# A change to a kernel

A Trainium2 kernel in raw Bass for eight cores. Each change is traced through the code before it is run; then its result is given, and at the end why.

## The inputs

From the reference program:

~~~python
D_MODEL = 1024
BATCH = 8
SEQ = 4096
DEPTH = 1
HEAD_DIM = 64
A_HEADS = 8
A_WIDTH = A_HEADS * HEAD_DIM
CHUNK = 128
B_HEADS = 8
B_KV_GROUPS = 2
B_HPG = B_HEADS // B_KV_GROUPS
B_WIDTH = B_HEADS * HEAD_DIM
KV_WIDTH = B_KV_GROUPS * HEAD_DIM
CMP_LEN = 32
CMP_STRIDE = 16
CMP_HIDDEN = 256
SEL_BLOCK = 64
SEL_TOPK = 16
WINDOW = 512
Q_BLOCK = 128
N_BUCKETS = 32
MAX_DISTANCE = 128
D_FF = 2816
MIX_WIDTH = A_WIDTH + B_WIDTH
SPLIT_WIDTHS = (2 * A_WIDTH, B_WIDTH, KV_WIDTH, KV_WIDTH, KV_WIDTH, KV_WIDTH, KV_WIDTH, KV_WIDTH, 3 * B_HEADS)
IN_COLS = sum(SPLIT_WIDTHS)
SPLIT_OFFSETS = tuple(int(v) for v in np.cumsum(SPLIT_WIDTHS)[:-1])
EPS = 1e-6
NEG = -1e30
FORCE = 1e6
SCALE = HEAD_DIM ** -0.5
def setup_inputs(seed: int = 0) -> dict:
    key = jax.random.key(seed)
    ks = jax.random.split(key, 32)
    nrm = lambda k, shape, s: jax.random.normal(k, shape, jnp.float32) * s
    gain = lambda k, shape: 1.0 + 0.05 * jax.random.normal(k, shape, jnp.float32)
    L = DEPTH
    return {
        "x": nrm(ks[0], (BATCH, SEQ, D_MODEL), 1.0),
        "ffn1_norm_g": gain(ks[1], (L, D_MODEL)),
        "ffn1_w_gate": nrm(ks[2], (L, D_MODEL, D_FF), D_MODEL ** -0.5),
        "ffn1_w_up": nrm(ks[3], (L, D_MODEL, D_FF), D_MODEL ** -0.5),
        "ffn1_w_down": nrm(ks[4], (L, D_FF, D_MODEL), D_FF ** -0.5),
        "mix_norm_g": gain(ks[5], (L, D_MODEL)),
        "w_in": nrm(ks[6], (L, D_MODEL, IN_COLS), D_MODEL ** -0.5),
        "gmlp_v_norm_g": gain(ks[7], (L, A_WIDTH)),
        "gmlp_w_s": nrm(ks[8], (L, A_HEADS, CHUNK, CHUNK), 0.5 * CHUNK ** -0.5),
        "gmlp_b_s": gain(ks[9], (L, A_HEADS, CHUNK)),
        "q_norm_g": gain(ks[10], (L, HEAD_DIM)),
        "k_norm_g": gain(ks[11], (L, 3, HEAD_DIM)),
        "cmp_pe": nrm(ks[12], (L, 2, CMP_LEN, HEAD_DIM), 0.1),
        "cmp_w1": nrm(ks[13], (L, 2, CMP_LEN * HEAD_DIM, CMP_HIDDEN), (CMP_LEN * HEAD_DIM) ** -0.5),
        "cmp_b1": nrm(ks[14], (L, 2, CMP_HIDDEN), 0.02),
        "cmp_w2": nrm(ks[15], (L, 2, CMP_HIDDEN, HEAD_DIM), CMP_HIDDEN ** -0.5),
        "cmp_b2": nrm(ks[16], (L, 2, HEAD_DIM), 0.02),
        "rel_bias": nrm(ks[17], (B_HEADS, N_BUCKETS), 0.5),
        "w_out": nrm(ks[18], (L, MIX_WIDTH, D_MODEL), MIX_WIDTH ** -0.5),
        "ffn2_norm_g": gain(ks[19], (L, D_MODEL)),
        "ffn2_w_gate": nrm(ks[20], (L, D_MODEL, D_FF), D_MODEL ** -0.5),
        "ffn2_w_up": nrm(ks[21], (L, D_MODEL, D_FF), D_MODEL ** -0.5),
        "ffn2_w_down": nrm(ks[22], (L, D_FF, D_MODEL), D_FF ** -0.5),
        "final_norm_g": gain(ks[23], (L, D_MODEL)),
    }
~~~

## The kernel

This version passes the check below. Parts that the changes do not touch are left out, as marked.

~~~python
import math
from contextlib import ExitStack
import numpy as np
import concourse.bass as bass
import concourse.mybir as mybir
from concourse.bass_utils import run_bass_kernel_spmd
F32 = mybir.dt.float32
BF16 = mybir.dt.bfloat16
AF = mybir.ActivationFunctionType
ALU = mybir.AluOpType
T = 4096
D = 1024
DFF = 2816
NF = 22
TB = 512
NBLK = T // TB
EPS = 1e-6
BIG = 30000.0
class Ev:
    counting = True
    def __init__(self, sem):
        self.sem = sem
        self.n = 0
        self.val = {}
    def up(self, *key, by=1):
        self.n += by
        if self.counting:
            self.val[key] = self.n
        assert self.val[key] == self.n
        return self.sem, by
    def dma(self, *key):
        return self.up(*key, by=16)
    def at(self, *key):
        return self.sem, 0 if self.counting else self.val[key]
    def all(self):
        return self.sem, 0 if self.counting else max(self.val.values())
class Queue:
    def __init__(self, eng):
        self.e = eng
        self.known = {}
    def wait_ge(self, sem, val):
        if self.known.get(sem.num, 0) < val:
            self.known[sem.num] = val
            self.e.wait_ge(sem, val)
class Count:
    def __getattr__(self, name):
        return lambda *a, **k: self
def _t5_bucket_np(d):
    n = np.maximum(d, 0)
    nf = np.maximum(n, 1).astype(np.float32)
    large = 16 + (np.log(nf / np.float32(16.0)) / np.float32(math.log(8.0)) * np.float32(16.0)).astype(np.int32)
    large = np.minimum(large, 31)
    return np.where(n < 16, n, large)
def _static_consts():
# ... lines 55 to 73 left out
    c["c_selmask"] = m[:, :, 0, :].reshape(8, 4, 128, 64).transpose(0, 2, 1, 3).copy()
    p = np.arange(128)[:, None]
    j = np.arange(128)[None, :]
    c["c_tw4"] = np.where(p > j, 0.0, -8.0 * BIG).astype(np.float32)
    s = np.arange(T)
    c["c_erows"] = (s[None, :] // 64 == np.arange(64)[:, None]).astype(np.float32)
    n = np.arange(256)[:, None]
    jb = np.arange(64)[None, :]
    ov = ((16 * n <= 64 * jb + 63) & (16 * n + 31 >= 64 * jb) & (n < 255)).astype(np.float32)
    one = (np.arange(256) < 255).astype(np.float32)[:, None]
    st = np.concatenate([one, ov[:, 1:]], axis=1)
    c["c_vcf_static"] = st.reshape(2, 128, 64).transpose(1, 0, 2).copy()
# ... lines 86 to 93 left out
    c["c_bd"] = bd
    c["c_tril"] = (np.arange(128)[:, None] <= np.arange(128)[None, :]).astype(np.float32)
    return c
def _prep_weights(inp):
    f = lambda a: np.ascontiguousarray(a, dtype=np.float32)
    w = {}
    for tag, pre in (("1", "ffn1"), ("2", "ffn2")):
        wg = inp[pre + "_w_gate"][0]
        wu = inp[pre + "_w_up"][0]
        wd = inp[pre + "_w_down"][0]
        w["wg" + tag] = f(wg.reshape(8, 128, NF, 128).transpose(2, 1, 0, 3))
        w["wu" + tag] = f(wu.reshape(8, 128, NF, 128).transpose(2, 1, 0, 3))
# ... lines 106 to 136 left out
COMPUTE = (
# ... lines 138 to 144 left out
NW = 10
DMAS = (
    ["csp", "cpl", "cer", "fst", "tabld", "selm", "wtv", "wtr", "ptv", "ptr", "wtvst", "wtrst"]
    + ["xld%d" % k for k in range(3)]
    + ["xlp%d" % k for k in range(3)]
    + ["xst%d" % k for k in range(3)]
    + ["W%d" % k for k in range(NW)]
    + ["pW%d" % k for k in range(NW)]
    + ["Wst%d" % k for k in range(NW)]
)
FFN_IN_X = {b: 2 * b + 2 for b in range(7)}
FFN_IN_X[7] = 13
FFN_IN_Z = {b: 2 * b + 1 for b in range(6)}
FFN_ORDER = [0]
for _b in range(NBLK):
    FFN_ORDER.append(FFN_IN_X[_b])
    if _b in FFN_IN_Z:
        FFN_ORDER.append(FFN_IN_Z[_b])
FFN_ORDER.append(15)
FFN_PLACE = {n: i for i, n in enumerate(FFN_ORDER)}
TM_BEFORE = {0: None, 15: 7}
TM_BEFORE.update({n: b for b, n in FFN_IN_X.items()})
TM_BEFORE.update({n: b + 1 for b, n in FFN_IN_Z.items()})
QK_COLS = [4, 5, 6, 7, 10, 11]
PJ_LAST = 3
def ncmp(b):
    n0 = 32 * b - 1 if b > 0 else 0
    return n0, 32 * b + 30 - n0 + 1
def vcf_tiles(b):
    n0, n = ncmp(b)
    return sorted({n0 // 128, (n0 + n - 1) // 128})
def cmp_tiles(c):
    return [0, 1] if c >= 16 else [0]
def win_tiles(c):
    return [kt for kt in range(c - 4, c + 1) if kt >= 0]
def sel_tiles(c):
    return [kt for kt in (c - 1, c) if kt >= 0] + list(range(0, c - 1))
def norm_steps(ni):
    return [("sq", ni, k) for k in range(8)] + [("ones", ni), ("ln", ni), ("rt", ni)] + [("hn", ni, k) for k in range(8)]
def ffn_groups(n, pre=None, mid=None, post=None):
    G = []
    for f in range(NF):
        for p in range(4):
            G.append((2, [("gate", n, f, p)]))
            if p == 1 and f:
                G[-1][1].append(("act", n, f - 1))
        G[-1][1].append(("th", n, f))
        for p in range(4):
            G.append((2, [("up", n, f, p)]))
            if p == 1:
                G[-1][1].append(("t", n, f))
        if pre is not None:
            if 1 <= f <= 4:
                G[-1][1].extend([("sq", pre, 2 * f - 2), ("sq", pre, 2 * f - 1)])
            if f == 6:
                G.append((8, [("ones", pre), ("ln", pre), ("rt", pre)]))
            if 8 <= f < 16:
                G[-1][1].append(("hn", pre, f - 8))
    G[-1][1].append(("act", n, NF - 1))
    for d in range(8):
        for p in range(11):
            G.append((2, [("dn", n, d, p)]))
            if p == 1 and d:
                G[-1][1].append(("dr", n, d - 1))
            if p == 4 and d and post is not None:
                G[-1][1].append(("sq", post, d - 1))
            if mid is not None and d < 2 and p in (2, 4, 6, 8):
                G[-1][1].append(("sq", mid, 4 * d + p // 2 - 1))
            if mid is not None and d >= 4 and p in (5, 8):
                G[-1][1].append(("hn", mid, 2 * (d - 4) + p // 7))
        if mid is not None and d == 2:
            G.append((8, [("ones", mid), ("ln", mid), ("rt", mid)]))
    G[-1][1].append(("dr", n, 7))
    if post is not None:
        G[-1][1].append(("sq", post, 7))
        G.append((8, [("ones", post), ("ln", post), ("rt", post)]))
        for k in range(4):
            G.append((1, [("hn", post, 2 * k), ("hn", post, 2 * k + 1)]))
    return G
def proj_groups(b):
    G = []
    def pj(j, after):
        for p in range(4):
            G.append((2, [("pj", b, j, p)]))
        G[-1][1].append((after, b, j))
    def cw(kv):
        for pc in range(8):
            G.append((4, [("cw", b, kv, pc)]))
    def hidden(kv, g):
        G.append((0.5, [("hadd", b, kv, g), ("hg", b, kv, g)]))
    def turned(kv, g):
        G.append((0.5, [("htr", b, kv, g), ("hcp", b, kv, g)]))
    def gm(ci):
        G.append((2, [("gmm", b, ci), ("gadd", b, ci)]))
    G.append((0.5, [("vn", b, ci) for ci in range(4)]))
    pj(8, "cs")
    pj(9, "cs")
    cw(0)
    hidden(0, 0)
    pj(0, "u")
    turned(0, 0)
    hidden(0, 1)
    pj(1, "u")
    turned(0, 1)
    pj(2, "u")
    G.append((1, [("kc", b), ("kc32", b), ("kcs", b)]))
    pj(3, "u")
    G.append((1, [("kbd", b), ("kln", b), ("kct", b)]))
    cw(1)
    hidden(1, 0)
    gm(0)
    gm(1)
    turned(1, 0)
    hidden(1, 1)
    gm(2)
    gm(3)
    turned(1, 1)
    G.append((0.5, [("vm", b, 0), ("vc", b, 0)]))
    G.append((0.5, [("vm", b, 1), ("vc", b, 1)]))
    return G
class Tile:
    def __init__(self, c, g, kind, keys, first, last):
        self.c, self.g, self.kind, self.keys, self.first, self.last = c, g, kind, keys, first, last
TILES = []
def attention_groups(b):
    G = []
    waiting = []
    lag = []
    units = [(4 * b + i // 2, i % 2) for i in range(8)]
    def settle(piece=None):
        while waiting and (piece is None or piece in waiting):
            G.append((0, [waiting.pop(0)]))
    def weigh(t):
        tile = TILES[t]
        u = (tile.c, tile.g)
        if tile.first:
            i = units.index(u)
            if i:
                settle(({"c": "p3", "w": "wc", "s": "sw"}[tile.kind],) + units[i - 1])
        G.append((0.4, [("pv", t)]))
        if tile.last:
            waiting.extend({"c": [("p1",) + u, ("p2",) + u, ("p3",) + u], "w": [("wc",) + u], "s": [("sw",) + u]}[tile.kind])
    def tile(*what):
        t = len(TILES)
        TILES.append(Tile(*what))
        G.append((0.6, [("sc", t)]))
        if waiting:
            G[-1][1].append(waiting.pop(0))
        if len(lag) == 2:
            weigh(lag.pop(0))
        G[-1][1].append(("ex", t))
        lag.append(t)
    def compressed_and_window(u):
        c, g = u
        cmps, wins = cmp_tiles(c), win_tiles(c)
        return ([(c, g, "c", nt, i == 0, i == len(cmps) - 1) for i, nt in enumerate(cmps)]
                + [(c, g, "w", kt, i == 0, i == len(wins) - 1) for i, kt in enumerate(wins)])
    def selected(u):
        c, g = u
        sels = sel_tiles(c)
        return [(c, g, "s", kt, i == 0, i == len(sels) - 1) for i, kt in enumerate(sels)]
    def mask(u):
        while any((TILES[t].c, TILES[t].g, TILES[t].kind) == (*u, "c") for t in lag):
            weigh(lag.pop(0))
        settle(("p2",) + u)
        G.append((0.3, [("nst",) + u, ("qm",) + u]))
    ahead = compressed_and_window(units[0])
    for i, u in enumerate(units):
        ahead += compressed_and_window(units[i + 1]) if i < 7 else []
        for what in ahead[:-2]:
            tile(*what)
        mask(u)
        for what in ahead[-2:]:
            tile(*what)
        if i >= 2 and i % 2 == 0:
            settle(("sw",) + units[i - 1])
            G.append((0.5, [("ytr", u[0] - 1), ("yc", u[0] - 1)]))
        sels = selected(u)
        ahead = sels[-2:] if i == 6 else []
        for what in sels[:-2] if i == 6 else sels:
            tile(*what)
    while lag:
        weigh(lag.pop(0))
    settle()
    G.append((0.5, [("ytr", 4 * b + 3), ("yc", 4 * b + 3)]))
    return G
def merged(A, B, end):
    ta, tb = sum(w for w, _ in A), sum(w for w, _ in B)
    out = []
    i = j = ca = cb = 0
    while i < len(A) or j < len(B):
        if j == len(B) or (i < len(A) and ca / ta <= end * cb / tb):
            out += A[i][1]
            ca += A[i][0]
            i += 1
        else:
            out += B[j][1]
            cb += B[j][0]
            j += 1
    return out
def between(b):
    L = []
    n3 = 4 * b + 2
    if b >= 0:
        for d in range(8):
            L += [("om", b, d), ("oa", b, d), ("sq", n3, d)]
    if b == 7:
        return L + norm_steps(n3)[8:]
    for i, j in enumerate(QK_COLS):
        L += [("pj", b + 1, j, p) for p in range(4)] + [("qsq", b + 1, j)]
        if b >= 0 and i == 1:
            L += [("ones", n3), ("ln", n3), ("rt", n3)]
        if i:
            L += [("bd", b + 1, QK_COLS[i - 1]), ("qk", b + 1, QK_COLS[i - 1])]
        if b >= 0 and i >= 2:
            L += [("hn", n3, 2 * i - 4), ("hn", n3, 2 * i - 3)]
    for ci in range(4):
        L += [("pvt", b + 1, ci), ("vg", b + 1, ci)]
        if ci == 0:
            L += [("bd", b + 1, 11), ("qk", b + 1, 11)]
        L += [("pr", b + 1, ci), ("vw", b + 1, ci)]
    return L + [("vrs", b + 1)]
def plan():
    L = norm_steps(0)
    A = ffn_groups(0, mid=4, post=1)
    for h in range(8):
        A[16 + 8 * h][1].append(("tab", h))
    for i in range(24):
        A[96 + 4 * i][1].append(("tabl", i))
    A[240][1].append(("tabs",))
    L += merged(A, [], 1)
    for b in range(-1, NBLK):
        if b >= 0:
            n = FFN_IN_X[b]
            A = ffn_groups(n, pre=4 * b - 1 if 1 <= b <= 6 else None, post=4 * b + 5 if b < 7 else None)
            L += merged(A, attention_groups(b), 0.95)
        L += between(b)
        if b < 7:
            A = ffn_groups(FFN_IN_Z[b], mid=4 * b + 8) if b in FFN_IN_Z else []
            L += merged(A, proj_groups(b + 1), 0.9)
    L += merged(ffn_groups(15, pre=27, post=31), [], 1)
    return L
PLAN = plan()
USES = []
for _s in PLAN:
    if _s[0] in ("gate", "up", "pj") and _s[3] == 0:
        USES.append(_s[0:3])
    elif _s[0] in ("om", "cw"):
        USES.append(_s)
    elif _s[0] == "dn" and _s[3] in (0, 4, 8):
        USES.append(("dn", _s[1], _s[2], _s[3] // 4))
USE_INDEX = {u: i for i, u in enumerate(USES)}
def first_use(u):
    if u[0] in ("gate", "up", "dn"):
        return (u[0], u[1] % 2) + u[2:]
    return (u[0], 0) + u[2:]
def build(shapes):
    nc = bass.Bass("TRN2", target_bir_lowering=False, dynamic_dma_scratch_size=8192)
    es = ExitStack()
    dr = {}
    for nm, shp in shapes.items():
        dr[nm] = nc.dram_tensor(nm, list(shp), F32, kind="ExternalInput").ap()
    outT = nc.dram_tensor("outT", [D, T], F32, kind="ExternalOutput").ap()
    fsc = nc.dram_tensor("fsc", [8, 128, 512], F32)
    scr = {}
    for nm in ("wg1", "wu1", "wd1", "wg2", "wu2", "wd2", "wfm", "wo", "w1", "wtm_v", "wtm_r"):
        scr[nm] = nc.dram_tensor("scr_" + nm, list(shapes[nm]), BF16).ap()
    def sb(name, shape, dt):
        return es.enter_context(nc.sbuf_tensor(name, shape, dt))
    xb = [sb("xb%d" % i, [128, 8, TB], F32) for i in range(3)]
    hF = sb("hF", [128, 8, TB], BF16)
    hP = sb("hP", [128, 8, TB], BF16)
    actT = sb("actT", [128, NF, TB], BF16)
    W = [sb("W%d" % i, [128, 1024], BF16) for i in range(NW)]
    rstd = [sb("rstd%d" % i, [128, 512], F32) for i in range(2)]
    rq = [sb("rq%d" % i, [128, 512], F32) for i in range(2)]
    th = [sb("th%d" % i, [128, 512], F32) for i in range(3)]
    vnb = [sb("vnb%d" % i, [128, 512], BF16) for i in range(4)]
    PT = [sb("PT%d" % i, [128, 512], BF16) for i in range(4)]
    yT = sb("yT", [128, 8, TB], BF16)
    QS = sb("QS", [128, 2, 4, 4, 128], BF16)
    yb = sb("yb", [128, 512], F32)
    ybb = sb("ybb", [128, 512], BF16)
    NS = [sb("NS%d" % g, [128, 128], BF16) for g in range(2)]
    KS = [sb("KS%d" % g, [128, T], BF16) for g in range(2)]
    KW = [sb("KW%d" % g, [128, 2 * TB], BF16) for g in range(2)]
    Vs = sb("Vs", [128, 2, 32, 65], BF16)
    Vw = sb("Vw", [128, 2, 8, 65], BF16)
    csrc = [sb("csrc%d" % kv, [128, 16 + TB], BF16) for kv in range(2)]
    kcT = [sb("kcT%d" % g, [128, 256], BF16) for g in range(2)]
    hidT = sb("hidT", [128, 2, 2, 2, 256], BF16)
    VCF = sb("VCF", [128, 2, 2, 128], BF16)
    TD = [sb("TD%d" % i, [128, 2, 4, 128], BF16) for i in range(2)]
    TS1 = [sb("TS1%d" % i, [128, 2, 4, 128], BF16) for i in range(2)]
    TCn = [sb("TCn%d" % i, [128, 2, 4, 128], BF16) for i in range(2)]
    EW = sb("EW", [128, 256], BF16)
    TW4 = sb("TW4", [128, 128], BF16)
    gates = sb("gates", [128, 4, 24], F32)
    selm = sb("selm", [128, 4, 64], F32)
    ident = sb("ident", [128, 128], BF16)
    bdm = sb("bdm", [128, 128], BF16)
    onesm = sb("onesm", [128, 128], BF16)
    WsT = sb("WsT", [128, 8, 128], BF16)
    bT = sb("bT", [128, 4, 128], F32)
    gvrow = sb("gvrow", [128, 512], F32)
    hbias = sb("hbias", [128, 2, 256], F32)
    b2row = sb("b2row", [128, 64], F32)
    b2col = sb("b2col", [128, 1], F32)
    w2sb = sb("w2sb", [128, 2, 2, 64], BF16)
    pesb = sb("pesb", [64, 2, 32], BF16)
    gnames = ("ffn1_norm_g", "mix_norm_g", "ffn2_norm_g", "final_norm_g")
    gcols = [sb("g_" + nm, [128, 8], F32) for nm in gnames]
    qgc = sb("qgc", [128, 1], F32)
    kgc = sb("kgc", [128, 3], F32)
    small = sb("small", [128, 64], F32)
    vsum = sb("vsum", [128, 8], F32)
    impb = sb("impb", [128, 64], F32)
    impw = sb("impw", [128, 64], F32)
    m8a = sb("m8a", [128, 8], F32)
    m8b = sb("m8b", [128, 8], F32)
    hid32 = sb("hid32", [32, 256], F32)
    hidb = sb("hidb", [32, 256], BF16)
    kc32 = sb("kc32", [128, 32], F32)
    kcsq = sb("kcsq", [128, 32], BF16)
    kcr = sb("kcr", [128, 32], F32)
    vtmp = sb("vtmp", [128, 4, 64], F32)
    psb = [es.enter_context(nc.psum_tensor("psb%d" % i, [128, 512], F32)) for i in range(8)]
    wtv = actT[:, 8:16, :].rearrange("p a t -> p (a t)").rearrange("p (k n) -> p k n", k=8)
    wtr = actT[:, 16:21, :].rearrange("p a t -> p (a t)")[:, 0:8 * 280].rearrange("p (k n) -> p k n", k=8)
    vge = [actT[:, 2 * ci:2 * ci + 2, :].rearrange("p a t -> p (a t)").bitcast(F32) for ci in range(4)]
    ohs = hP[0:33, 0:2, :].rearrange("p a t -> p (a t)").bitcast(F32)
    rbx = hP[0:33, 2, 0:16].bitcast(F32)
    tril = hP[:, 3, 0:256].bitcast(F32)
    wst32 = [hP[:, 4 + 2 * hh:6 + 2 * hh, :].rearrange("p a t -> p (a t)").bitcast(F32).rearrange("p (h t) -> p h t", h=4) for hh in range(2)]
    sqb = PT[0:2]
    stage = [xb[2][:, i, :] for i in range(6)]
    S = {nm: Ev(es.enter_context(nc.semaphore("s_" + nm))) for nm in COMPUTE}
    for nm in DMAS:
        S[nm] = Ev(es.enter_context(nc.semaphore("d_" + nm)))
    def rows_of(src2d, nparts):
        a = src2d.ap
        return bass.AP(src2d.tensor, src2d.offset, [[0, nparts], [a[-1][0], a[-1][1]]])
    def w8(i):
        return W[i % NW][:].rearrange("p (k m) -> p k m", k=8)
    def w4(i):
        return W[i % NW][:].rearrange("p (j n) -> p j n", j=4)
    def is_first(u):
        return u == first_use_at[first_use(u)]
    first_use_at = {}
    for u in USES:
        first_use_at.setdefault(first_use(u), u)
    def landed(u):
        i = USE_INDEX[u]
        return S["%s%d" % ("pW" if is_first(u) else "W", i % NW)].at(i)
    def used(u):
        if u[0] == "dn":
            return S["dmm"].at(*u[1:])
        return S[u[0]].at(*u[1:])
    def weight(u, of):
        i = USE_INDEX[u]
        if u[0] in ("gate", "up"):
            return of["%s%d" % ("wg" if u[0] == "gate" else "wu", 1 + u[1] % 2)][u[2]], w8(i)
        if u[0] == "dn":
            f0, f1 = 8 * u[3], min(8 * u[3] + 8, NF)
            return of["wd%d" % (1 + u[1] % 2)][u[2]][:, f0:f1, :], w8(i)[:, 0:f1 - f0, :]
        if u[0] == "cw":
            return of["w1"][u[2], :, 4 * u[3]:4 * u[3] + 4, :], w4(i)
        return of["wfm" if u[0] == "pj" else "wo"][u[2]], w8(i)
    def x_landed(b):
        return S["%s%d" % ("xld" if b < 3 else "xlp", b % 3)].at(b, 7)
    TABLES = [(TD, 256, 511, 128), (TS1, 384, 511, 128), (TCn, 353, 496, 16)]
    def bias_tables(tile):
        g = tile.g
        if tile.kind == "c":
            near = 128 - 8 * tile.c + 128 * tile.keys
            return [(EW[:, near:near + 128], TCn[i][:, g, :, :]) for i in range(2)] if near >= 0 else []
        return [(ident[:, :], t) for t in key_tables(tile)]
    def key_tables(tile):
        g = tile.g
        if tile.keys == tile.c:
            return [TD[0][:, g, :, :], TD[1][:, g, :, :]]
        if tile.keys == tile.c - 1:
            return [TS1[0][:, g, :, :], TS1[1][:, g, :, :]]
        if tile.kind == "w" and tile.keys == tile.c - 4:
            return [TW4[:, :].unsqueeze(1).to_broadcast([128, 4, 128])]
        return []
    bank_of = {}
    def norm_source(ni):
        return hF if ni % 4 in (0, 2) else hP
    def walk(handlers):
        for s in PLAN:
            if s[0] in handlers:
                handlers[s[0]](*s[1:])
    def tensor_program(q):
        pe = q.e
        tenant = {}
        turn = {"A": 0, "S": 0, "Z": 0, "M": 0}
        rings = {"A": [0, 1, 2], "S": [3, 4], "Z": [3, 4, 5, 6, 7], "M": [3, 4, 5, 6, 7, 0, 1, 2]}
        def claim(use, ring, *let_go):
            if isinstance(ring, int):
                bank = ring
            else:
                bank = rings[ring][turn[ring] % len(rings[ring])]
                turn[ring] += 1
            if bank in tenant:
                q.wait_ge(*S[tenant[bank][0]].at(*tenant[bank][1:]))
            tenant[bank] = let_go
            bank_of[use] = bank
        def tab(h):
            if h == 0:
                q.wait_ge(*S["csp"].all())
                q.wait_ge(*S["memset"].at("rbx"))
            claim(("tab", h), "Z", "tabcp", h)
            pe.matmul(psb[bank_of["tab", h]][:, :], lhsT=rbx[:, h:h + 1].to_broadcast([33, 128]), rhs=ohs,
                      start=True, stop=True).then_inc(*S["tabmm"].up(h))
        def ones(ni):
            claim(("ss", ni), "M" if ni % 4 == 2 else "A", "ln", ni)
            if ni == 0:
                q.wait_ge(*S["memset"].at("ones"))
            for k in range(8):
                q.wait_ge(*S["sq"].at(ni, k))
                mm = pe.matmul(psb[bank_of["ss", ni]][:, :], lhsT=onesm[:, :], rhs=norm_source(ni)[:, k, :], start=k == 0, stop=k == 7)
            mm.then_inc(*S["ssum"].up(ni))
        def gate(n, f, p):
            if p == 0:
                claim(("gate", n, f), "A", "t", n, f)
                q.wait_ge(*landed(("gate", n, f)))
            wt = w8(USE_INDEX["gate", n, f])
            ni = 4 * (n // 2) + 2 * (n % 2)
            for k in (2 * p, 2 * p + 1):
                q.wait_ge(*S["h"].at(ni, k))
                mm = pe.matmul(psb[bank_of["gate", n, f]][:, :], lhsT=wt[:, k, :], rhs=hF[:, k, :], start=k == 0, stop=k == 7)
            if p == 3:
                mm.then_inc(*S["gate"].up(n, f))
        def up(n, f, p):
            if p == 0:
                claim(("up", n, f), "A", "act", n, f)
                q.wait_ge(*landed(("up", n, f)))
            wt = w8(USE_INDEX["up", n, f])
            for k in (2 * p, 2 * p + 1):
                mm = pe.matmul(psb[bank_of["up", n, f]][:, :], lhsT=wt[:, k, :], rhs=hF[:, k, :], start=k == 0, stop=k == 7)
            if p == 3:
                mm.then_inc(*S["up"].up(n, f))
        def dn(n, d, p):
            if p == 0:
                claim(("dn", n, d), "A", "dn", n, d)
            s = p // 4
            if p % 4 == 0:
                q.wait_ge(*landed(("dn", n, d, s)))
            wt = w8(USE_INDEX["dn", n, d, s])
            for f in (2 * p, 2 * p + 1):
                q.wait_ge(*S["act"].at(n, f))
                mm = pe.matmul(psb[bank_of["dn", n, d]][:, :], lhsT=wt[:, f - 8 * s, :], rhs=actT[:, f, :], start=f == 0, stop=f == NF - 1)
            if p in (3, 7, 10):
                mm.then_inc(*S["dmm"].up(n, d, s))
# ... lines 600 to 612 left out
        def bd(b, j):
            claim(("bd", b, j), "M", "qln", b, j)
            q.wait_ge(*S["cpl"].all())
            q.wait_ge(*S["qsq"].at(b, j))
            pe.matmul(psb[bank_of["bd", b, j]][:, :], lhsT=bdm[:, :], rhs=sqb[QK_COLS.index(j) % 2][:, :],
                      start=True, stop=True).then_inc(*S["bd"].up(b, j))
        def pv_tokens(b, ci):
            qs = slice(128 * ci, 128 * ci + 128)
            claim(("pv", b, ci), "M", "vg", b, ci)
            q.wait_ge(*S["wtv" if b else "ptv"].at(b))
            for k in range(8):
                mm = pe.matmul(psb[bank_of["pv", b, ci]][:, :], lhsT=hP[:, k, qs], rhs=wtv[:, k, :], start=k == 0, stop=k == 7)
            mm.then_inc(*S["pv"].up(b, ci))
        def pr(b, ci):
            qs = slice(128 * ci, 128 * ci + 128)
            claim(("pr", b, ci), "M", "gat", b, ci)
            q.wait_ge(*S["wtr" if b else "ptr"].at(b))
            for k in range(8):
                mm = pe.matmul(psb[bank_of["pr", b, ci]][:, 0:280], lhsT=hP[:, k, qs], rhs=wtr[:, k, :], start=k == 0, stop=k == 7)
            mm.then_inc(*S["pr"].up(b, ci))
        def gmm(b, ci):
            claim(("gmm", b, ci), "Z", "gadd", b, ci)
            q.wait_ge(*S["vn"].at(b, ci))
            for jj in range(4):
                for hh in range(2):
                    h = 2 * jj + hh
                    mm = pe.matmul(psb[bank_of["gmm", b, ci]][64 * hh:64 * hh + 64, 128 * jj:128 * jj + 128],
                                   lhsT=vnb[ci][:, 64 * h:64 * h + 64], rhs=WsT[:, h, :],
                                   start=True, stop=True, skip_group_check=True)
            mm.then_inc(*S["gmm"].up(b, ci))
# ... lines 643 to 667 left out
        def htr(b, kv, g):
            n0, n = ncmp(b)
            claim(("htr", b, kv, g), "Z", "hcp", b, kv, g)
            q.wait_ge(*S["hg"].at(b, kv, g))
            for ch in range(2):
                mm = pe.matmul(psb[bank_of["htr", b, kv, g]][:, 32 * ch:32 * ch + n], lhsT=hidb[0:n, 128 * ch:128 * ch + 128],
                               rhs=ident[0:n, 0:n], start=True, stop=True, skip_group_check=True)
            mm.then_inc(*S["htr"].up(b, kv, g))
        def kc(b):
            n0, n = ncmp(b)
            claim(("kc", b), "Z", "kc32", b)
            q.wait_ge(*S["hcp"].at(b, 0, 1))
            for g in range(2):
                for ch in range(2):
                    mm = pe.matmul(psb[bank_of["kc", b]][64 * g:64 * g + 64, 0:n], lhsT=w2sb[:, 0, ch, :], rhs=hidT[:, 0, g, ch, n0:n0 + n],
                                   start=ch == 0, stop=ch == 1, skip_group_check=True)
            mm.then_inc(*S["kc"].up(b))
        def kbd(b):
            n0, n = ncmp(b)
            claim(("kbd", b), "Z", "kln", b)
            q.wait_ge(*S["kcs"].at(b))
            pe.matmul(psb[bank_of["kbd", b]][:, 0:n], lhsT=bdm[:, :], rhs=kcsq[:, 0:n], start=True, stop=True).then_inc(*S["kbd"].up(b))
        def vm(b, g):
            claim(("vm", b, g), "Z", "vc", b, g)
            bank = psb[bank_of["vm", b, g]]
            q.wait_ge(*S["hcp"].at(b, 1, 1))
            for i, nt in enumerate(vcf_tiles(b)):
                for ch in range(2):
                    mm = pe.matmul(bank[:, 64 * i:64 * i + 64], lhsT=hidT[:, 1, g, ch, 128 * nt:128 * nt + 128], rhs=w2sb[:, 1, ch, :],
                                   start=ch == 0, stop=ch == 1, skip_group_check=True)
            mm.then_inc(*S["vm"].up(b, g))
        def sc(t):
# ... lines 700 to 719 left out
            for ti, (rows, table) in enumerate(tabs):
                mm = pe.matmul(bank[:, :].rearrange("p (h q) -> p h q", h=4), lhsT=rows, rhs=table, start=False, stop=ti == len(tabs) - 1)
            mm.then_inc(*S["sc"].up(t))
        def pv(t):
            tile = TILES[t]
            b, c, g = tile.c // 4, tile.c, tile.g
            if tile.kind == "c":
# ... lines 727 to 730 left out
                v = VCF[:, g, tile.keys, :]
            elif tile.kind == "w":
                if tile.first:
                    claim(("ow", c, g), 6, "wtmp", c, g)
# ... lines 735 to 747 left out
        def nst(c, g):
            claim(("nst", c, g), "S", "qm", c, g)
            q.wait_ge(*S["ns"].at(c, g))
            pe.matmul(psb[bank_of["nst", c, g]][:, 0:128], lhsT=NS[g][:, :], rhs=ident[:, :], start=True, stop=True).then_inc(*S["nst"].up(c, g))
        def ytr(c):
            claim(("ytr", c), "S", "yc", c)
            q.wait_ge(*S["yb2"].at(c, 1))
            for jj in range(4):
                mm = pe.matmul(psb[bank_of["ytr", c]][:, 128 * jj:128 * jj + 128], lhsT=ybb[:, 128 * jj:128 * jj + 128], rhs=ident[:, :],
                               start=True, stop=True, skip_group_check=True)
            mm.then_inc(*S["ytr"].up(c))
        def om(b, d):
            claim(("om", b, d), "M", "oa", b, d)
            q.wait_ge(*landed(("om", b, d)))
            wt = w8(USE_INDEX["om", b, d])
            q.wait_ge(*S["gm"].at(b, 3))
            for k in range(8):
                if k >= 4:
                    q.wait_ge(*S["yc"].at(4 * b + 3))
                mm = pe.matmul(psb[bank_of["om", b, d]][:, :], lhsT=wt[:, k, :], rhs=yT[:, k, :], start=k == 0, stop=k == 7)
            mm.then_inc(*S["om"].up(b, d))
        walk(dict(tab=tab, ones=ones, gate=gate, up=up, dn=dn, pj=pj, bd=bd, pvt=pv_tokens, pv=pv, pr=pr, gmm=gmm, cw=cw, htr=htr, kc=kc,
                  kbd=kbd, vm=vm, sc=sc, nst=nst, ytr=ytr, om=om))
    def scalar_program(q):
        act = q.e
        def tab(h):
            q.wait_ge(*S["tabmm"].at(h))
            act.copy(out=xb[2][:, h, :], in_=psb[bank_of["tab", h]][:, :]).then_inc(*S["tabcp"].up(h))
            q.wait_ge(*S["tabcp"].at(h))
            act.dma_start(out=fsc.ap()[h], in_=xb[2][:, h, :]).then_inc(*S["fst"].dma(h))
        def tabl(i):
            q.wait_ge(*S["fst"].all())
            st, hh = i // 4, i % 4
            table, off, step, np_ = TABLES[st % 3]
            act.dma_start(out=stage[st][0:np_, 128 * hh:128 * hh + 128],
                          in_=bass.AP(fsc, (st // 3 * 4 + hh) * 65536 + off, [[step, np_], [1, 128]])).then_inc(*S["tabld"].dma(st, hh))
        def sq(ni, k):
            b, which = ni // 4, ni % 4
            if which == 0:
                q.wait_ge(*x_landed(b))
                if b:
                    q.wait_ge(*S["up"].at(0 if b == 1 else 2 * b - 3, NF - 1))
            elif which == 1:
                q.wait_ge(*S["dn"].at(2 * b, k))
                if b == 0:
# ... lines 793 to 796 left out
                if b >= 2:
                    q.wait_ge(*S["ssum"].at(4 * b - 5))
            elif which == 2:
                q.wait_ge(*S["oa"].at(b, k))
                q.wait_ge(*S["up"].at(FFN_IN_X[b], NF - 1))
            else:
                q.wait_ge(*S["dn"].at(2 * b + 1, k))
# ... lines 804 to 807 left out
        def ln(ni):
            q.wait_ge(*S["ssum"].at(ni))
            if ni >= 4:
                q.wait_ge(*rstd_read[ni])
            act.activation(out=rstd[ni % 2][:], in_=psb[bank_of["ss", ni]][:, :], func=AF.Ln, scale=1.0 / D, bias=EPS).then_inc(*S["ln"].up(ni))
        def rt(ni):
            q.wait_ge(*S["ln"].at(ni))
            act.activation(out=rstd[ni % 2][:], in_=rstd[ni % 2][:], func=AF.Exp, scale=-0.5).then_inc(*S["rt"].up(ni))
        rstd_read = {}
        before = {}
# ... lines 818 to 824 left out
        def tanh(n, f):
            i = NF * FFN_PLACE[n] + f
            q.wait_ge(*S["gate"].at(n, f))
            if i >= 3:
                q.wait_ge(*S["act"].at(FFN_ORDER[(i - 3) // NF], (i - 3) % NF))
            act.activation(out=th[i % 3][:], in_=psb[bank_of["gate", n, f]][:, :], func=AF.Tanh, scale=0.5).then_inc(*S["th"].up(n, f))
        def cs(b, j):
            q.wait_ge(*S["pj"].at(b, j))
            if b:
                q.wait_ge(*S["ctail"].at(b - 1, j - 8))
            else:
                q.wait_ge(*S["memset"].all())
            act.copy(out=csrc[j - 8][:, 16:16 + TB], in_=psb[bank_of["pj", b, j]][:, :]).then_inc(*S["cs"].up(b, j))
        def u(b, j):
            q.wait_ge(*S["pj"].at(b, j))
            act.activation(out=yT[:, j, :], in_=psb[bank_of["pj", b, j]][:, :], func=AF.Gelu_apprx_tanh).then_inc(*S["u"].up(b, j))
        def qsq(b, j):
            i = QK_COLS.index(j)
            q.wait_ge(*S["pj"].at(b, j))
            if i >= 2:
                q.wait_ge(*S["bd"].at(b, QK_COLS[i - 2]))
            act.activation(out=sqb[i % 2][:, :], in_=psb[bank_of["pj", b, j]][:, :], func=AF.Square).then_inc(*S["qsq"].up(b, j))
        def qk(b, j):
            i = QK_COLS.index(j)
            q.wait_ge(*S["bd"].at(b, j))
            if i >= 2:
                q.wait_ge(*S["qk"].at(b, QK_COLS[i - 2]))
            elif b:
                q.wait_ge(*S["qk"].at(b - 1, QK_COLS[4 + i]))
            act.activation(out=rq[i % 2][:, :], in_=psb[bank_of["bd", b, j]][:, :], func=AF.Ln, scale=1.0 / 64, bias=EPS).then_inc(*S["qln"].up(b, j))
            q.wait_ge(*S["qln"].at(b, j))
            act.activation(out=rq[i % 2][:, :], in_=rq[i % 2][:, :], func=AF.Exp, scale=-0.5).then_inc(*S["qex"].up(b, j))
        def vg(b, ci):
            q.wait_ge(*S["pv"].at(b, ci))
            q.wait_ge(*S["dmm"].at(2 * b, 7, 2))
            act.activation(out=vge[ci], in_=psb[bank_of["pv", b, ci]][:, :], func=AF.Gelu_apprx_tanh).then_inc(*S["vg"].up(b, ci))
            q.wait_ge(*S["vg"].at(b, ci))
            if b:
                q.wait_ge(*S["gmm"].at(b - 1, ci))
            act.activation(out=vnb[ci][:], in_=vge[ci], func=AF.Square, accum_out=vsum[:, ci:ci + 1]).then_inc(*S["vss"].up(b, ci))
        def vw(b, ci):
            c = 4 * b + ci
            pr = psb[bank_of["pr", b, ci]]
            q.wait_ge(*S["pr"].at(b, ci))
            act.copy(out=Vs[:, :, c, 0:64], in_=pr[:, 0:128].rearrange("p (g d) -> p g d", g=2)).then_inc(*S["vsc"].up(c))
            act.copy(out=Vw[:, :, c % 8, 0:64], in_=pr[:, 128:256].rearrange("p (g d) -> p g d", g=2)).then_inc(*S["vwc"].up(c))
            if b:
                q.wait_ge(*S["scoef"].at(4 * b - 1, 1))
            act.activation(out=gates[:, ci, :], in_=pr[:, 256:280], func=AF.Tanh, scale=0.5).then_inc(*S["gat"].up(b, ci))
        def vrs(b):
            q.wait_ge(*S["vss"].at(b, 3))
            if b:
                q.wait_ge(*S["vn"].at(b - 1, 3))
            act.activation(out=vsum[:, 4:8], in_=vsum[:, 0:4], func=AF.Ln, scale=1.0 / 512, bias=EPS).then_inc(*S["vln"].up(b))
            q.wait_ge(*S["vln"].at(b))
            act.activation(out=vsum[:, 4:8], in_=vsum[:, 4:8], func=AF.Exp, scale=-0.5).then_inc(*S["vex"].up(b))
        def hg(b, kv, g):
            n0, n = ncmp(b)
            q.wait_ge(*S["hadd"].at(b, kv, g))
            if (b, kv, g) != (0, 0, 0):
                q.wait_ge(*(S["htr"].at(b, kv, 0) if g else S["htr"].at(b, 0, 1) if kv else S["htr"].at(b - 1, 1, 1)))
            act.activation(out=hidb[0:n, :], in_=hid32[0:n, :], func=AF.Gelu_apprx_tanh).then_inc(*S["hg"].up(b, kv, g))
        def hcp(b, kv, g):
            n0, n = ncmp(b)
            q.wait_ge(*S["htr"].at(b, kv, g))
            if (b, kv, g) == (0, 0, 0):
                q.wait_ge(*S["memset"].all())
            act.copy(out=hidT[:, kv, g, :, n0:n0 + n],
                     in_=psb[bank_of["htr", b, kv, g]][:, 0:64].rearrange("p (c n) -> p c n", c=2)[:, :, 0:n]).then_inc(*S["hcp"].up(b, kv, g))
        def kcs(b):
            n0, n = ncmp(b)
            q.wait_ge(*S["kc32"].at(b))
            act.activation(out=kcsq[:, 0:n], in_=kc32[:, 0:n], func=AF.Square).then_inc(*S["kcs"].up(b))
        def kln(b):
            n0, n = ncmp(b)
            q.wait_ge(*S["kbd"].at(b))
            if b:
                q.wait_ge(*S["kct"].at(b - 1))
            act.activation(out=kcr[:, 0:n], in_=psb[bank_of["kbd", b]][:, 0:n], func=AF.Ln, scale=1.0 / 64, bias=EPS).then_inc(*S["kln"].up(b))
            q.wait_ge(*S["kln"].at(b))
            act.activation(out=kcr[:, 0:n], in_=kcr[:, 0:n], func=AF.Exp, scale=-0.5).then_inc(*S["kex"].up(b))
        def ex(t):
            q.wait_ge(*S["sc"].at(t))
            act.activation(out=PT[t % 4][:, :], in_=psb[bank_of["sc", t]][:, :], func=AF.Exp, scale=0.125).then_inc(*S["ex"].up(t))
        def qm(c, g):
            sr = slice(64 * (1 - g), 64 * (1 - g) + 64)
            q.wait_ge(*S["nst"].at(c, g))
            act.copy(out=QS[sr, g, c % 4, :, :], in_=psb[bank_of["nst", c, g]][sr, 0:128].unsqueeze(1).to_broadcast([64, 4, 128])).then_inc(*S["qm"].up(c, g))
        def yc(c):
            ci = c % 4
            q.wait_ge(*S["ytr"].at(c))
            act.copy(out=yT[:, 4:8, 128 * ci:128 * ci + 128],
                     in_=psb[bank_of["ytr", c]][:, :].rearrange("p (a q) -> p a q", a=4)).then_inc(*S["yc"].up(c))
        walk(dict(tab=tab, tabl=tabl, sq=sq, ln=ln, rt=rt, th=tanh, cs=cs, u=u, qsq=qsq, qk=qk, vg=vg, vw=vw, vrs=vrs, hg=hg, hcp=hcp,
                  kcs=kcs, kln=kln, ex=ex, qm=qm, yc=yc))
    def vector_program(q):
# ... lines 921 to 942 left out
        def tabs():
            q.wait_ge(*S["tabld"].all())
            q.wait_ge(*S["memset"].all())
            v.memset(TCn[0][32:33, :, :, :], -8.0 * BIG).then_inc(*S["tabs0"].up("mask"))
            for g in range(2):
                for ti, (table, off, step, np_) in enumerate(TABLES):
                    src = stage[3 * g + ti][0:np_, :].rearrange("p (h q) -> p h q", h=4)
                    v.tensor_scalar(out=table[0][0:np_, g, :, :], in0=src, scalar1=8.0, scalar2=None, op0=ALU.mult).then_inc(*S["tabs0"].up(g, ti))
                    q.wait_ge(*S["tabs0"].at(g, ti))
                    v.scalar_tensor_tensor(out=table[1][0:np_, g, :, :], in0=src, scalar=8.0, in1=table[0][0:np_, g, :, :],
                                           op0=ALU.mult, op1=ALU.subtract).then_inc(*S["tabs"].up(g, ti))
        def hn(ni, k):
            b = ni // 4
            x = xb[b % 3]
            g = gcols[ni % 4][:, k:k + 1]
            q.wait_ge(*S["rt"].at(ni))
            if ni % 4 == 3:
                v.scalar_tensor_tensor(out=x[:, k, :], in0=x[:, k, :], scalar=g, in1=rstd[ni % 2][:],
                                       op0=ALU.mult, op1=ALU.mult).then_inc(*S["xf"].up(b, k))
            else:
                v.scalar_tensor_tensor(out=norm_source(ni)[:, k, :], in0=x[:, k, :], scalar=g, in1=rstd[ni % 2][:],
                                       op0=ALU.mult, op1=ALU.mult).then_inc(*S["h"].up(ni, k))
        def t_step(n, f):
            i = NF * FFN_PLACE[n] + f
            q.wait_ge(*S["th"].at(n, f))
            v.scalar_tensor_tensor(out=th[i % 3][:], in0=th[i % 3][:], scalar=1.0, in1=psb[bank_of["gate", n, f]][:, :],
                                   op0=ALU.add, op1=ALU.mult).then_inc(*S["t"].up(n, f))
# ... lines 970 to 983 left out
        def dr_step(n, d):
            x = xb[n // 2 % 3]
            q.wait_ge(*S["dmm"].at(n, d, 2))
            v.scalar_tensor_tensor(out=x[:, d, :], in0=psb[bank_of["dn", n, d]][:, :], scalar=0.25, in1=x[:, d, :],
                                   op0=ALU.mult, op1=ALU.add).then_inc(*S["dn"].up(n, d))
        def qk(b, j):
# ... lines 990 to 995 left out
            if j < 8:
# ... lines 997 to 1001 left out
                op.then_inc(*S["qk"].up(b, j))
            elif j == 10:
                for g in range(2):
                    rs = slice(64 * g, 64 * g + 64)
# ... lines 1006 to 1014 left out
        def vw(b, ci):
            q.wait_ge(*S["gat"].at(b, ci))
            v.tensor_scalar(out=gates[:, ci, :], in0=gates[:, ci, :], scalar1=0.5, scalar2=0.5, op0=ALU.mult, op1=ALU.add).then_inc(*S["gatf"].up(b, ci))
        def vn(b, ci):
            q.wait_ge(*S["vex"].at(b))
            if b:
                q.wait_ge(*S["gmm"].at(b - 1, ci))
            v.scalar_tensor_tensor(out=vnb[ci][:], in0=vge[ci], scalar=vsum[:, 4 + ci:5 + ci], in1=gvrow[:],
                                   op0=ALU.mult, op1=ALU.mult).then_inc(*S["vn"].up(b, ci))
        def gadd(b, ci):
            qs = slice(128 * ci, 128 * ci + 128)
            q.wait_ge(*S["gmm"].at(b, ci))
            if ci:
                q.wait_ge(*S["gm"].at(b, ci - 1))
            elif b:
                q.wait_ge(*S["yb2"].at(4 * b - 1, 1))
            v.tensor_tensor(out=yb[:], in0=psb[bank_of["gmm", b, ci]][:, :], in1=bT[:].rearrange("p a t -> p (a t)"), op=ALU.add).then_inc(*S["gadd"].up(b, ci))
            q.wait_ge(*S["gadd"].at(b, ci))
            q.wait_ge(*S["u"].at(b, 3))
            v.tensor_tensor(out=yT[:, 0:4, qs], in0=yb[:].rearrange("p (a t) -> p a t", a=4), in1=yT[:, 0:4, qs],
                            op=ALU.mult).then_inc(*S["gm"].up(b, ci))
        def hadd(b, kv, g):
            n0, n = ncmp(b)
            q.wait_ge(*S["cw"].at(b, kv, 7))
            if b == 0 and g == 0:
                v.tensor_tensor(out=hbias[:, kv, :], in0=psb[bank_of["hb", kv]][:, 0:256], in1=hbias[:, kv, :], op=ALU.add).then_inc(*S["hbias"].up(kv))
                q.wait_ge(*S["hbias"].at(kv))
            if (b, kv, g) != (0, 0, 0):
                q.wait_ge(*(S["hg"].at(b, kv, 0) if g else S["hg"].at(b, 0, 1) if kv else S["hg"].at(b - 1, 1, 1)))
            v.tensor_tensor(out=hid32[0:n, :], in0=psb[bank_of["cw", b, kv, g]][0:n, 0:256], in1=hbias[0:n, kv, :], op=ALU.add).then_inc(*S["hadd"].up(b, kv, g))
            if g == 1:
                v.tensor_copy(out=csrc[kv][:, 0:16], in_=csrc[kv][:, TB:TB + 16]).then_inc(*S["ctail"].up(b, kv))
        def kc32_step(b):
            n0, n = ncmp(b)
            q.wait_ge(*S["kc"].at(b))
            v.tensor_scalar(out=kc32[:, 0:n], in0=psb[bank_of["kc", b]][:, 0:n], scalar1=b2col[:, 0:1], scalar2=None, op0=ALU.add).then_inc(*S["kc32"].up(b))
        def kct(b):
            n0, n = ncmp(b)
            q.wait_ge(*S["kex"].at(b))
            for g in range(2):
                rs = slice(64 * g, 64 * g + 64)
                op = v.scalar_tensor_tensor(out=kcT[g][rs, n0:n0 + n], in0=kc32[rs, 0:n], scalar=kgc[rs, 0:1], in1=kcr[rs, 0:n],
                                            op0=ALU.mult, op1=ALU.mult)
            op.then_inc(*S["kct"].up(b))
        def vc(b, g):
            bank = psb[bank_of["vm", b, g]]
            q.wait_ge(*S["vm"].at(b, g))
            for i, nt in enumerate(vcf_tiles(b)):
                op = v.tensor_tensor(out=VCF[:, g, nt, 0:64], in0=bank[:, 64 * i:64 * i + 64], in1=b2row[:, :], op=ALU.add)
            op.then_inc(*S["vc"].up(b, g))
        def p1(c, g):
            o3 = psb[5][:, :].rearrange("p (h x) -> p h x", h=4)
            q.wait_ge(*S["pvc"].at(c, g))
            v.tensor_scalar(out=small[:, 8:12], in0=o3[:, :, 64], scalar1=1e-30, scalar2=None, op0=ALU.max).then_inc(*S["lmax"].up(c, g))
            q.wait_ge(*S["lmax"].at(c, g))
            v.reciprocal(out=small[:, 12:16], in_=small[:, 8:12]).then_inc(*S["lrec"].up(c, g))
# ... lines 1071 to 1077 left out
        def p2(c, g):
            sr = slice(64 * (1 - g), 64 * (1 - g) + 64)
            q.wait_ge(*S["imp"].at(c, g, 3))
            v.max(out=m8a[:], in_=impb[:]).then_inc(*S["max1"].up(c, g))
            q.wait_ge(*S["max1"].at(c, g))
            v.match_replace(out=impw[:], in_to_replace=m8a[:], in_values=impb[:], imm_value=-1e30).then_inc(*S["mrep"].up(c, g))
            q.wait_ge(*S["mrep"].at(c, g))
            v.max(out=m8b[:], in_=impw[:]).then_inc(*S["max2"].up(c, g))
            q.wait_ge(*S["max2"].at(c, g))
            v.tensor_scalar(out=NS[g][:, sr], in0=impb[:], scalar1=m8b[:, 7:8], scalar2=-BIG, op0=ALU.is_lt, op1=ALU.mult).then_inc(*S["ns"].up(c, g))
        def gate_of(c, g, br):
            return gates[:, c % 4, br * 8 + g * 4: br * 8 + g * 4 + 4]
        def p3(c, g):
            o3 = psb[5][:, :].rearrange("p (h x) -> p h x", h=4)
            q.wait_ge(*S["gatf"].at(c // 4, c % 4))
            v.tensor_tensor(out=small[:, 16:20], in0=gate_of(c, g, 0), in1=small[:, 12:16], op=ALU.mult).then_inc(*S["coef"].up(c, g))
            q.wait_ge(*S["coef"].at(c, g))
            if c % 4:
                q.wait_ge(*S["yb2"].at(c - 1, g))
            else:
                q.wait_ge(*S["gm"].at(c // 4, 3))
            v.tensor_tensor(out=yb[:, 256 * g:256 * g + 256].rearrange("p (h d) -> p h d", h=4), in0=o3[:, :, 0:64],
                            in1=small[:, 16:20].unsqueeze(2).to_broadcast([128, 4, 64]), op=ALU.mult).then_inc(*S["yb0"].up(c, g))
# ... lines 1101 to 1128 left out
        def oa(b, d):
            x = xb[b % 3]
            q.wait_ge(*S["om"].at(b, d))
            v.tensor_tensor(out=x[:, d, :], in0=psb[bank_of["om", b, d]][:, :], in1=x[:, d, :], op=ALU.add).then_inc(*S["oa"].up(b, d))
# ... lines 1133 to 1137 left out
        def small_constants():
            p.dma_start(out=bdm[:], in_=dr["c_bd"]).then_inc(*S["cpl"].dma("bdm"))
            p.dma_start(out=ident[:], in_=dr["c_ident"]).then_inc(*S["cpl"].dma("ident"))
            p.dma_start(out=TW4[:], in_=dr["c_tw4"]).then_inc(*S["cpl"].dma("TW4"))
            p.dma_start(out=EW[:], in_=dr["c_ew"]).then_inc(*S["cpl"].dma("EW"))
            p.dma_start(out=w2sb[:], in_=dr["w2"]).then_inc(*S["cpl"].dma("w2sb"))
            p.dma_start(out=pesb[:], in_=dr["pe"]).then_inc(*S["cpl"].dma("pe"))
            for g in range(2):
                p.dma_start(out=VCF[:, g, :, 64:128], in_=dr["c_vcf_static"]).then_inc(*S["cpl"].dma("vcf", g))
        def block_rows():
            for g in range(2):
                p.dma_start(out=KS[g][64 * (1 - g):64 * (1 - g) + 64, :], in_=dr["c_erows"]).then_inc(*S["cer"].dma(g))
        def token_weights():
            q.wait_ge(*S["dmm"].at(0, 7, 2))
            p.dma_start(out=wtv, in_=dr["wtm_v"]).then_inc(*S["ptv"].dma(0))
            p.dma_start(out=wtr, in_=dr["wtm_r"]).then_inc(*S["ptr"].dma(0))
# ... lines 1154 to 1182 left out
        def const(name, out, in_):
            sp.dma_start(out=out, in_=in_).then_inc(*S["csp"].dma(name))
        def load_x(b):
            for k in range(8):
                sp.dma_start(out=xb[b][:, k, :], in_=dr["xT"][128 * k:128 * k + 128, b * TB:b * TB + TB]).then_inc(*S["xld%d" % b].dma(b, k))
        def load_block_constants(b):
            if b:
                q.wait_ge(*S["imp"].at(4 * b - 1, 1, 0))
            sp.dma_start(out=selm[:], in_=dr["c_selmask"][b]).then_inc(*S["selm"].dma(b))
# ... lines 1192 to 1213 left out
        def store_token_weights():
            q.wait_ge(*S["ptv"].at(0))
            sp.dma_start(out=scr["wtm_v"], in_=wtv).then_inc(*S["wtvst"].dma(0))
            q.wait_ge(*S["ptr"].at(0))
            sp.dma_start(out=scr["wtm_r"], in_=wtr).then_inc(*S["wtrst"].dma(0))
        def load_token_weights(b):
            q.wait_ge(*S["dmm"].at(2 * b, 7, 2))
            q.wait_ge(*S["wtvst"].at(0))
            q.wait_ge(*S["wtrst"].at(0))
            sp.dma_start(out=wtv, in_=scr["wtm_v"]).then_inc(*S["wtv"].dma(b))
            sp.dma_start(out=wtr, in_=scr["wtm_r"]).then_inc(*S["wtr"].dma(b))
# ... lines 1225 to 1262 left out
        def _(eng):
            tensor_program(Queue(eng))
        @block.scalar
        def _(eng):
            scalar_program(Queue(eng))
        @block.vector
        def _(eng):
            vector_program(Queue(eng))
        @block.gpsimd
        def _(eng):
            gpsimd_program(Queue(eng))
        @block.sync
        def _(eng):
            sync_program(Queue(eng))
# ... lines 1277 to 1279 left out
_CACHE = {}
# ... lines 1281 to 1300 left out
~~~

## The check

Each version is built for the chip and then run in the instruction-level simulator with its race detector on. The run must end, and the outputs must be finite and agree with the reference within bounds. A version can fail by a data race, a semaphore race, a deadlock, NaN or inf, wrong values, a read of memory that it has not written, or a refusal by the build. The simulator fills memory that was never written with NaN and refuses most reads of bytes that still belong to an earlier tile. The race detector takes semaphore waits and drains, with what follows from them, as order. Queue order serves between TensorE's matmuls and transposes, except in the row-tile case below; on another engine it does not order a compute instruction's write after an earlier compute instruction's read, whatever the distance. It also counts as data races, when nothing orders them, two engines on one PSUM bank and 32-partition quadrant, reads included; two matmuls from different row tiles of one tiling mode into one bank and quadrant; and two Pool instructions in which different Q7 cores both read or both write the same 16 partitions, the cores being counted from each operand's start partition. A wait on an engine's compute instruction covers its earlier compute instructions. Most reads of SBUF or PSUM bytes last written under another tensor's name are refused, padding included.

## Change 1, to the kernel above

~~~diff
--- before.py
+++ after.py
@@ -342,14 +342,17 @@
             cb += B[j][0]
             j += 1
     return out
-def between(b):
+def flat(groups):
+    return [s for _, steps in groups for s in steps]
+def between(b, rest=()):
     L = []
     n3 = 4 * b + 2
     if b >= 0:
         for d in range(8):
             L += [("om", b, d), ("oa", b, d), ("sq", n3, d)]
     if b == 7:
-        return L + norm_steps(n3)[8:]
+        a = len(rest) - 11
+        return L + flat(rest[:a]) + norm_steps(n3)[8:11] + flat(rest[a:]) + norm_steps(n3)[11:]
     for i, j in enumerate(QK_COLS):
         L += [("pj", b + 1, j, p) for p in range(4)] + [("qsq", b + 1, j)]
         if b >= 0 and i == 1:
@@ -372,17 +375,25 @@
     for i in range(24):
         A[96 + 4 * i][1].append(("tabl", i))
     A[240][1].append(("tabs",))
-    L += merged(A, [], 1)
+    L += flat(A)
+    ahead = None
     for b in range(-1, NBLK):
         if b >= 0:
-            n = FFN_IN_X[b]
-            A = ffn_groups(n, pre=4 * b - 1 if 1 <= b <= 6 else None, post=4 * b + 5 if b < 7 else None)
+            A = ahead or ffn_groups(FFN_IN_X[b], pre=4 * b - 1 if b >= 1 else None, post=4 * b + 5)
+            ahead = None
+            if b == 7:
+                A, rest = A[:-22], A[-22:]
+                A[-1][1].append(rest[1][1].pop())
             L += merged(A, attention_groups(b), 0.95)
-        L += between(b)
-        if b < 7:
-            A = ffn_groups(FFN_IN_Z[b], mid=4 * b + 8) if b in FFN_IN_Z else []
+        L += between(b, rest if b == 7 else ())
+        if b in (-1, 6):
+            A = ffn_groups(FFN_IN_X[b + 1], post=5 if b < 0 else None)
+            begun = (9 if b < 0 else 7) * 8
+            A, ahead = A[:begun], A[begun:]
             L += merged(A, proj_groups(b + 1), 0.9)
-    L += merged(ffn_groups(15, pre=27, post=31), [], 1)
+        elif b < 6:
+            L += merged(ffn_groups(FFN_IN_Z[b], mid=4 * b + 8), proj_groups(b + 1), 0.9)
+    L += flat(ffn_groups(15, pre=27, post=31))
     return L
 PLAN = plan()
 USES = []
~~~

### Trace

1. The hunks, in order.
- `flat(groups)` is new and concatenates the steps of groups. It touches no buffer.
- `between(b, rest=())`, for b == 7 only, puts the last 22 groups of FFN 13 (two output columns d) around `ones/ln/rt` of norm 30. It touches rings "A" and "M", `rstd[0]`, hF, actT and xb[0].
- `merged(ffn 0, [], 1)` becomes `flat(A)`.
- The attention loop takes `ahead` where it is set, and at b == 7 splits off `rest` and moves one `dr`.
- The tail of the loop: at b = -1 the first 72 groups of FFN 2 join `proj_groups(0)`. At b = 6 the first 56 groups of FFN 13 join `proj_groups(7)`. Touched are hF, actT, th, banks 0 to 2 and the W slots.
- FFN 15 becomes `flat`.

2. Does `flat` equal the old call? With B empty, `merged` takes `j == len(B)` at once and appends A in order. The steps are identical, so this closes.

3. The cuts. Without `pre`, each f gives 4 gate and 4 up groups, so 72 groups are f = 0..8 and 56 are f = 0..6, ending after a complete up. `("act", n, f - 1)` sits in gate f, p = 1, so act(2,8) is the tenth group of neither cut but falls in `ahead`, with gate 9. Nothing is lost or doubled. At b = 0, `ahead` was built with `post=5`, the old value, and `pre` was None. For b = 1..6, `pre=4b-1` and `post=4b+5` as before. At b = 7, `ahead` was built with neither, as before, so the wider `b >= 1` condition is not evaluated there.

4. FFN sequence. The old order 0, 2, 1, 4, ..., 14, 13, 15 is unchanged, as the first groups of FFN 2 and FFN 13 move only earlier past projections and the last 22 groups of FFN 13 still stand before FFN 15. `FFN_PLACE` thus still numbers th slots properly: th(2,0) has i = 22 and waits on act(0,19), traced earlier; th(13,0) has i = 308, (308-3)//22 = 13, FFN_ORDER[13] = 14, so it waits on act(14,19), done in attention(6).

5. Is hF ready and free when FFN 2 starts in proj(0)? Its ni is 4*(2//2)+0 = 4; FFN 0 has `mid=4`, whose hn steps lie in d = 4..7 of FFN 0. The gate waits `S["h"].at(ni, k)`. The projections read hP, and the mix norm 1 is in hP. For FFN 13, ni = 4*6+2 = 26. `between(6)` emits hn(26, 2i-4) and (2i-3) for i = 2..5, which is all eight columns, ahead of the moved gates. The next hF writer is sq(30,k), which waits `S["up"].at(FFN_IN_X[b], NF - 1)` = up(13,21). Between, hF has no other norm: 28 was the mid of FFN 11. This closes.

6. The aliases of actT are the sharpest question. vge[ci] is actT[:, 2ci:2ci+2], read by vn; wtv is actT 8..15 and wtr 16..20. Will act(2,f) overwrite vge before vn(0,ci) reads it? In `merged`, A[0] goes first (0 <= 0), then ca > 0 while cb = 0, so B[0], the four vn steps, comes second. act(2,0) belongs to group 9, so it is traced after all vn. Vector order alone does not order a write after a read. `act_step` is left out, so its wait cannot be quoted. The printed map it can use, `TM_BEFORE`, gives 2 -> 0 and 13 -> 7, which remain the token projections just before those FFNs. The same interleaving with vn already stands for `FFN_IN_Z`, 1 -> 1 for instance. No order that a printed wait supplied is removed.

7. The store of wtv to scratch at block 0 reads actT 8..15. The first act into that range is act(2,8), which the cut at 72 leaves in attention(0). pvt(0) and pr(0) stand in between(-1), earlier than FFN 2. The order of the store against act(2,8) lies in left-out lines; the plan position relative to proj(0) is not worse, since act(2,8) still follows all of proj(0). For block 7, `load_token_weights` waits `dmm.at(14, 7, 2)`, in attention(6), before the move.

8. PSUM in proj plus FFN. FFN uses ring "A" = 0,1,2 and projection claims shown use "Z" = 3..7. Gate and up alternate: gate(f+2) takes the bank of up(f), whose owner is act(n,f), traced at gate f+1. This holds across the cut: gate(2,9) needs act(2,7), traced at gate 8. The claims of pj, cw and `hb` are left out; hb exists only at b = 0, where A was idle before. Whether hb uses a bank of A cannot be seen, and no finding is built on it.

9. Weights. `USES` and `USE_INDEX` come from PLAN, so the slots i % 10 follow the new order. First uses keep their mutual order: FFN 0, pj and cw of block 0, om, FFN 1. FFN 2 uses are repeats (`u[1] % 2` = 0), on the "W" semaphores. A mixture of first and repeated uses already occurs in FFN 1 with proj(1), with the roles swapped. A load in plan order depends on uses ten earlier, so a cycle is not likely. The bodies of the loading loops are left out.

10. b = 7: `A[-22:]` is d = 6 and d = 7, 11 groups each. rest[1] is `[("dn",13,6,1), ("dr",13,5)]`; pop takes dr(13,5), appended after dn(13,5,10). This matters: om(7,d) runs through all eight banks of "M", including that of dn(13,5), and claim waits for dn(13,5). With dr traced before om, Vector meets it first, so no cycle.

11. `a = 22 - 11 = 11`. Order: eight om/oa/sq, dn(13,6,0..10), ones/ln/rt(30), dn(13,7,0..10) with dr(13,6) at p = 1 and dr(13,7) last, then hn(30,0..7). `norm_steps(n3)[8:11]` is exactly ones, ln, rt.

12. Could ones(30) claim the bank of dn(13,6), whose dr comes later in the plan? Then TensorE waits for dr(13,6). Vector, after the last oa, reaches dr(13,6), which waits only `dmm.at(13,6,2)`, already issued before ones. It does not need ssum(30). So this is a stall at most. dn(13,7) may meet the ss bank and waits on ln(30), which needs only ssum(30), issued before. Both close.

13. Data at the end. dr(13,·) writes xb[6%3] = xb[0]; block 7 uses xb[1]. sq(30) overwrites hF while dn(13,6..7) reads only actT. hn(30) waits rt(30), hence ones has read the squares. rstd[0] was last read by hn(26) or earlier even norms, all traced before; the `rstd_read` construction is left out. act(15,f) rewrites actT: Vector meets dr(13,7), which waits `dmm.at(13, 7, 2)`, before any act(15). The Trainium skill's PSUM page says PSUM writes land in issue order on TensorE, so this covers every earlier dn read's matmul. sq(27,k) waits `dn.at(13,k)`, before it in the plan.

14. Weighing. No wait found refers to a step later in the same engine's blocking order, no norm source is overwritten early, and the dr that would have closed a cycle was moved. The riskiest new access is act(2,0..7) and act(13,0..6) into vge. The plan puts vn first and TM_BEFORE names the right block; the wait itself is unseen. The hb bank and the Sync placement remain unseen too. The forecast is a pass.

Verdict before the run: it passes the check (chance of passing: 80 in 100).

### Result

The version passed the check. It also gave the right result on a Trainium2 chip.

## Why change 1 passed

A near version deadlocked:

~~~text
DeadlockException: Deadlock detected!
simulate(): machine quiescent with 5 timeline(s) still parked — deadlock:
  Core 0: PE waits for DVE, DVE waits for PE.
  Core 0: PE is stuck at I-24482 (EventSemaphore, just before kernel.py:777): s_dn (Sem120) is 117 and must be >= 118. DVE I-36746 (TensorScalarPtr, kernel.py:997) would add 1, but comes 3 instructions after I-36743, where DVE is stuck; 10 more instructions would add to it.
  Core 0: DVE is stuck at I-36743 (EventSemaphore, just before kernel.py:1142): s_om (Sem184) is 63 and must be >= 64. PE I-24491 (Matmult, kernel.py:777) would add 1, but comes 9 instructions after I-24482, where PE is stuck.
[cut]
~~~

From that version to this one:

~~~diff
--- before.py
+++ after.py
@@ -384,4 +384,5 @@
             if b == 7:
                 A, rest = A[:-22], A[-22:]
+                A[-1][1].append(rest[1][1].pop())
             L += merged(A, attention_groups(b), 0.95)
         L += between(b, rest if b == 7 else ())
~~~

The place most likely to break was block 7, where `om(7,0..7)` was put ahead of the last two output columns of FFN 13. Ring "M" holds all eight banks, so the eight `om` claims must meet the bank still owned by `dn(13,5)`; `claim` then waits for that tenant's release, `dr(13,5)`. In `ffn_groups` that step rides on the second group of column 6 (`if p == 1 and d`), which `A[-22:]` moves behind the `om`/`oa` steps.

`A[-1][1].append(rest[1][1].pop())` moves it back in front of them. Vector then does `dr(13,5)` before any `oa(7,d)`.

The near version lacks only that line. FFN 13 stands at place 14, so `s_dn` 118 = 14·8 + 6 is `dr(13,5)`, and `s_om` 64 is `om(7,7)`. TensorE waits for 118 before issuing `om(7,7)`. Vector waits for 64 in `oa(7,7)`, three instructions ahead of the `dr` that would give 118. The rule comes from the code and the message: each engine runs its steps in PLAN order, so a bank's release must not stand behind a step that needs the claimant.

`dr(13,6)` can stay late: no step that Vector runs before it needs `ones(30)`, and it waits only for `dmm` of column 6, issued before `ones(30)`.

The trace in hindsight. Step 10 decided it: it named the popped `dr`, the eight-bank ring and the cycle that the near run shows. Step 12 rightly closed the other late release. Its remark that `ln(30)` "needs only ssum(30)" is false: the printed `ln` also waits on `rstd_read[ni]` where `ni >= 4`, and how that entry is built is not printed.

Step 14 is false in "act(13,0..6)": `("act", n, f - 1)` sits at gate f, so 56 groups (f = 0..6) hold act(13,0..5), and act(13,6) comes with gate 7, in `ahead`.

Steps 6, 7, 8, 9 and 13 left waits in unprinted lines open: `act_step`, the scratch stores, the `hb` bank, the weight loads, `rstd_read`. The pass shows no race or deadlock in the simulator there, without showing which lines order them; the chip run gave the right result.

To carry over. When steps are moved behind others that claim PSUM banks round a whole ring, list each bank's tenant at the split and check that its releasing step stands, on the releasing engine, before any step that waits for the new claimant.
